# A change to a kernel

A Trainium2 kernel in raw Bass. Each change is traced through the code before it is run; then its result is given, and at the end why.

## The inputs

From the reference program:

~~~python
D_MODEL = 1024
BATCH = 1
SEQ = 256
DEPTH = 1
MEM_LEN = 256
D_RNN = D_MODEL
LRU_HEADS = 16
LRU_HEAD_DIM = D_RNN // LRU_HEADS
LRU_CONV = 4
LRU_C = 8.0
D_CONV = D_MODEL
CONF_KERNEL = 31
N_BRANCH = 2
D_IN = 2 * D_RNN + 2 * D_CONV + N_BRANCH * D_MODEL
XA_HEADS = 4
XA_HEAD_DIM = D_MODEL // XA_HEADS
N_EXPERTS = 32
TOP_K = 4
D_EXPERT = D_MODEL
SWIGLU_ALPHA = 1.702
SWIGLU_LIMIT = 7.0
MOE_BLOCK = 256
NORM_EPS = 1e-5
kernel_name = "hybrid_rglru_conformer_xattn_moe_encoder"
~~~

The reference program's inputs, by name, type and shape:

~~~text
x: float32 [1, 256, 1024]
mem: float32 [1, 256, 1024]
norm_mix_g: float32 [1, 1024]
w_in: float32 [1, 1024, 6144]
b_branch_gate: float32 [1, 2, 1024]
lru_conv_w: float32 [1, 4, 1024]
lru_conv_b: float32 [1, 1024]
lru_w_a: float32 [1, 2, 16, 64, 64]
lru_b_a: float32 [1, 2, 1024]
lru_w_i: float32 [1, 2, 16, 64, 64]
lru_b_i: float32 [1, 2, 1024]
lru_lambda: float32 [1, 2, 1024]
w_rnn_out: float32 [1, 1024, 1024]
conf_dw_w: float32 [1, 31, 1024]
conf_dw_b: float32 [1, 1024]
conf_ln_g: float32 [1, 1024]
conf_ln_b: float32 [1, 1024]
w_conf_out: float32 [1, 1024, 1024]
w_out: float32 [1, 1024, 1024]
norm_xa_g: float32 [1, 1024]
norm_mem_g: float32 [1, 1024]
xa_w_q: float32 [1, 1024, 1024]
xa_w_kv: float32 [1, 1024, 2048]
xa_w_o: float32 [1, 1024, 1024]
norm_ffn_g: float32 [1, 1024]
router_w: float32 [1, 1024, 32]
router_b: float32 [1, 32]
exp_w_up: float32 [1, 32, 1024, 2048]
exp_b_up: float32 [1, 32, 2048]
exp_w_down: float32 [1, 32, 1024, 1024]
exp_b_down: float32 [1, 32, 1024]
final_norm_g: float32 [1024]
~~~

## The kernel

This version passes the check below. Parts that the changes do not touch are left out, as marked.

~~~python
from contextlib import ExitStack
# ... lines 2 to 7 stand in the diff
ACT = mybir.ActivationFunctionType
AX = mybir.AxisListType
P = 128
D = 1024
KT = D // P
T = 256
TT = T // P
HEADS = 4
HD = D // HEADS
# ... lines 17 to 20 left out
SWIGLU_ALPHA, LIMIT = 1.702, 7.0
LRU_TAPS, CONF_TAPS = 4, 31
# ... lines 23 to 29 stand in the diff
CAP = 64
MAX_ROUNDS = T // CAP
JOBS_MAX = NE * MAX_ROUNDS
POS_W = NE * (MAX_ROUNDS + 1)
NBANK = 4
(P_MIX_G, P_LRU_CB, P_BA, P_BI, P_LAM, P_DW_B, P_LN_G, P_LN_B, P_XA_G, P_MEM_G, P_FFN_G, P_GATE_B,
# ... lines 36 to 47 stand in the diff
    + [("q", i) for i in range(4)]
    + [("score", h) for h in range(HEADS)]
    + [("probT", 0), ("probT", 1), ("attn", 0), ("probT", 2), ("attn", 1), ("probT", 3), ("attn", 2), ("attn", 3)]
    + [("o", i) for i in range(4)] + [("sum_xf", 0), ("gfin", 0), ("gfin", 1), ("logitT", 0), ("logit", 0)]
    + [("htok", i) for i in range(4)] + [("rank", 0), ("gateT", 0)]
)
# ... lines 54 to 59 stand in the diff
               "ga": (w_in, 4 * D), "gb": (w_in, 5 * D), "k": (w_kv, 0), "v": (w_kv, D),
               "ya": (w_rnn_out, 0), "yb": (w_conf_out, 0), "wo": (w_out, 0), "q": (w_q, 0),
               "o": (w_o, 0)}
    with ExitStack() as ctx:
        def sb(name, shape, dt=F32):
# ... lines 65 to 78 stand in the diff
        glu = act_tile("glu", T + CONF_TAPS - 1)
        cv = act_tile("cv")
# ... lines 81 to 86 stand in the diff
        lru_h = act_tile("lru_h")
        gate_a, gate_b = glu[:, :, 0:T], xr[:, :, 0:T]
# ... lines 89 to 95 stand in the diff
        ghot = sig[:, 1, T:2 * T].rearrange("p (t n e) -> p t n e", t=TT, n=TOP)
        par = sb("par", [P, KT, N_PAR])
        ident = sb("ident", [P, P])
        ones = sb("ones", [P, P])
        before = sb("before", [P, P])
        stat = sb("stat", [P, T])
        mstat = sb("mstat", [P, T])
        lam = sb("lam", [P, 7, KT, 2])
# ... lines 104 to 141 left out
        y_ps = ctx.enter_context(nc.psum_tensor("y_ps", [P, TT, D], F32))
        x_in, mem_in, par_in, lruw_in, router_in, gfin_in = map(sem, (
# ... lines 144 to 149 stand in the diff
        logitT_ready = sem("logitT_ready")
        x_sq, m_sq, ln_sq, x1_sq, xf_sq = map(sem, ("x_sq", "m_sq", "ln_sq", "x1_sq", "xf_sq"))
        var_ready, root_ready = sem("var_ready"), sem("root_ready")
        lam_abs, lam_exp, lam_ready = sem("lam_abs"), sem("lam_exp"), sem("lam_ready")
        h_ready, mem_ready = sem("h_ready"), sem("mem_ready")
        sig_ready, glu_ready, xr_ready, gl_ready, k_ready, v_ready = map(sem, (
            "sig_ready", "glu_ready", "xr_ready", "gl_ready", "k_ready", "v_ready"))
        conv_ready, xc_ready, centred, ln_ready, swish_ready = map(sem, (
            "conv_ready", "xc_ready", "centred", "ln_ready", "swish_ready"))
# ... lines 159 to 166 stand in the diff
        chunk_used, bias_in, bias_used = sem("chunk_used"), sem("bias_in"), sem("bias_used")
        pick_ready, wpickT_done, wpickT_ready, gathered, xtok_ready, xgT_done, xg_ready = map(sem, (
            "pick_ready", "wpickT_done", "wpickT_ready", "gathered", "xtok_ready", "xgT_done", "xg_ready"))
        gclip_ready, sigm_ready, act_ready, actT_done, actT_ready = map(sem, (
            "gclip_ready", "sigm_ready", "act_ready", "actT_done", "actT_ready"))
        job_out_ready, y_done, ysum_ready, yvar_ready, yroot_ready, y_ready, stored = map(sem, (
            "job_out_ready", "y_done", "ysum_ready", "yvar_ready", "yroot_ready", "y_ready", "stored"))
        gate_ready = sem("gate_ready")
        v_chain, uclip_ready, ug_ready = sem("v_chain"), sem("uclip_ready"), sem("ug_ready")
        bank_g, bank_u, bank_x, bank_a = bank
        def pair(x):
            return x[:].rearrange("p (m t) -> p m t", m=2)
        def ps(name, i=0):
            return bank[AT[(name, i)] % NBANK]
        def wait_product(eng, name, i=0):
            eng.wait_ge(product, AT[(name, i)] + 1)
# ... lines 183 to 185 left out
        for i in range(4):
            read.update({("cg", i): (sig_ready, i + 1), ("cv", i): (glu_ready, i + 1), ("xr", i): (xr_ready, i + 1),
                         ("gr", i): (gl_ready, i + 1), ("k", i): (k_ready, i + 1), ("v", i): (v_ready, i + 1),
# ... lines 189 to 211 stand in the diff
                    return w_up[e, P * s:P * (s + 1), :].rearrange("a p n -> p (a n)")
                k = 2 * (s - UP_CHUNKS)
                return w_down[e, P * k:P * (k + 2), :].rearrange("a (k p) n -> p (a k) n", p=P)
            def expert_slot(s):
# ... lines 216 to 236 stand in the diff
                first = sp.snap((((r + 3) >> 2) + 1) & 1)
                base = sp.snap(r * NE)
                with sp.Fori(first, NE) as e:
                    job = sp.snap(base + e)
                    sp.wait_ge(bias_used, job)
                    sp.dma_start(bup_row, b_up[bass.ds(e, 1), :]).then_inc(bias_in, 16)
                    for s in range(SLOTS):
                        sp.wait_ge(chunk_used, job * SLOTS + (s + 1))
                        sp.dma_start(expert_slot(s), expert_source(bass.ds(e, 1), s)).then_inc(loaded[s], 16)
# ... lines 246 to 250 left out
        def _(pool):
# ... lines 252 to 259 left out
            pool.iota(iota_i[:], pattern=[[1, P]], base=0, channel_multiplier=0).then_inc(consts, 1)
            pool.memset(glu[:, :, 0:CONF_LEFT], 0.0).then_inc(consts, 1)
# ... lines 262 to 267 stand in the diff
            a.dma_start(par[:], par_d).then_inc(par_in, 16)
            a.dma_start(memT, memT_d).then_inc(mem_in, 16)
            a.wait_ge(zeroed, 1)
            for d in range(2):
                for g, w in enumerate((lru_w_a, lru_w_i)):
                    for odd in range(2):
                        src = w[d].rearrange("(m o) i j -> o i m j", o=2)[odd]
                        a.dma_start(lru_gate_w[64 * odd:64 * odd + 64, 2 * d + g, :, 64 * odd:64 * odd + 64],
                                    src).then_inc(lruw_in, 16)
            a.dma_start(router[:], router_w.rearrange("(k p) e -> p k e", p=P)).then_inc(router_in, 16)
            a.dma_start(rb_row[:], router_b).then_inc(router_in, 16)
            a.dma_start(bd_sb[:], b_down).then_inc(router_in, 16)
# ... lines 280 to 305 stand in the diff
            def copy_v(i):
                wait_product(a, "v", i)
                a.activation(val[:, :, COLS * i:COLS * (i + 1)], pair(ps("v", i)), ACT.Copy).then_inc(v_ready, 1)
            def lru_sigmoids(d):
                for i in range(4):
                    for name, bias, dst in (("ra", P_BA, lru_a), ("ri", P_BI, lru_u)):
                        wait_product(a, f"{name}{d}", i)
                        for m in range(2):
                            a.activation(dst[:, 2 * i + m, :], ps(f"{name}{d}", i)[:, m * T:(m + 1) * T], ACT.Sigmoid,
                                         bias=par[:, 2 * i + m, bias + d:bias + d + 1]).then_inc(lru_gates, 1)
            def lru_coefficients(d):
                a.wait_ge(lru_gates, 16 * (d + 1))
                for m in range(KT):
                    a.activation(lru_t[:, m, :], lru_a[:, m, :], ACT.Tanh, scale=lam[:, 5, m, d:d + 1])
# ... lines 320 to 325 stand in the diff
                                 ACT.Sqrt).then_inc(lru_root, 1)
            def merge_gate(name, col, dst):
                for i in range(4):
                    wait_product(a, name, i)
# ... lines 330 to 354 stand in the diff
                a.activation(lru_a[:, 2 * i:2 * i + 2, :], xT[:, 2 * i:2 * i + 2, :], ACT.Square).then_inc(done, 1)
            for i in range(4):
# ... lines 357 to 365 stand in the diff
                a.wait_ge(smax_ready, h + 1)
                for t in range(TT):
                    a.activation(prob[:, h, t, :], ps("score", h)[:, t * T:(t + 1) * T], ACT.Exp,
                                 bias=sm[:, 1, h, t:t + 1], scale=HD ** -0.5,
                                 accum_out=sm[:, 2, h, t:t + 1]).then_inc(sexp_ready, 1)
            for name, i in (("probT", 0), ("probT", 1), ("attn", 0), ("probT", 2), ("attn", 1), ("probT", 3),
                            ("attn", 2), ("attn", 3)):
                wait_product(a, name, i)
# ... lines 374 to 380 stand in the diff
            for i in range(2):
                wait_product(a, "gfin", i)
                a.activation(gfin[:, 512 * i:512 * (i + 1)], ps("gfin", i)[:], ACT.Copy).then_inc(gfin_ready, 1)
            wait_product(a, "logitT")
            a.activation(lgT, ps("logitT")[:, 0:T], ACT.Copy).then_inc(logitT_ready, 1)
            for i in range(4):
                wait_product(a, "htok", i)
                a.activation(h_tok[:, i // 2, 512 * (i % 2):512 * (i % 2) + 512], ps("htok", i)[:],
                             ACT.Copy).then_inc(htok_ready, 1)
# ... lines 390 to 419 left out
        def _(pe):
            def product_bank(name, i=0):
                n = AT[(name, i)]
                if n >= NBANK:
                    pe.wait_ge(*read[PRODUCTS[n - NBANK]])
                return bank[n % NBANK]
            def sum_channels(name, src, start_wait):
                dst = product_bank(name)
                for s, v in start_wait:
                    pe.wait_ge(s, v)
                for k in range(KT):
                    last = nc.tensor.matmul(dst[:, 0:T], ones[:], src[:, k, :], start=k == 0, stop=k == KT - 1)
                last.then_inc(product, 1)
            def project(name, i, src, token_major=False, arrives=None):
                n = CHUNK_AT[(name, i)]
                dst = product_bank(name, i)
                w = pre_slot[n % PRE_SLOTS]
                pe.wait_ge(pre_loaded[n % PRE_SLOTS], 16 * (n // PRE_SLOTS + 1))
                for m in range(2):
                    for k in range(KT):
                        if arrives and m == 0:
                            pe.wait_ge(*arrives(k))
                        if token_major:
                            lhsT, rhs = src[:, k, m * P:(m + 1) * P], w[:, k, :]
                        else:
# ... lines 445 to 460 stand in the diff
                    for g, name in enumerate((f"ra{d}", f"ri{d}")):
                        dst = product_bank(name, i)
                        for m in range(2):
                            last = nc.tensor.matmul(dst[:, m * T:(m + 1) * T], lru_gate_w[:, 2 * d + g, 2 * i + m, :],
                                                    xc[:, 2 * i + m, :], start=True, stop=True)
                        last.then_inc(product, 1)
# ... lines 467 to 493 stand in the diff
                for t in range(TT):
                    for k in range(2):
                        last = nc.tensor.matmul(dst[:, t * T:(t + 1) * T], qT[:, 2 * h + k, t * P:(t + 1) * P],
                                                keyT[:, 2 * h + k, :], start=k == 0, stop=k == 1)
                last.then_inc(product, 1)
            def transpose_prob(h):
                dst = product_bank("probT", h)
                pe.wait_ge(prob_ready, h + 1)
# ... lines 502 to 506 left out
            def attend(h):
# ... lines 508 to 513 left out
                last.then_inc(product, 1)
            transpose_prob(0)
            for h in range(HEADS):
                if h + 1 < HEADS:
# ... lines 518 to 524 stand in the diff
                    last = nc.tensor.matmul(y_ps[:, t, k * P:(k + 1) * P], xT[:, k, t * P:(t + 1) * P], ident[:],
                                            start=k % 4 == 0, stop=False, skip_group_check=True)
            last.then_inc(chunk_used, SLOTS)
            pe.wait_ge(gfin_in, 16)
            for i in range(2):
                nc.tensor.matmul(product_bank("gfin", i)[:], ones[0:1, :], gfin_row[:, 512 * i:512 * (i + 1)],
                                 start=True, stop=True).then_inc(product, 1)
# ... lines 532 to 585 left out
            with pe.Fori(0, jobs) as j:
# ... lines 587 to 615 left out
                for k in range(KT):
# ... lines 617 to 619 left out
                    for half in range(2):
                        col = D * (k % 2) + 512 * half
# ... lines 622 to 642 left out
        def _(v):
            done = [0]
            def step(ins, lag=0):
                done[0] += 1
                ins.then_inc(v_chain, 1)
                if done[0] > lag:
                    v.wait_ge(v_chain, done[0] - lag)
            def variance(name, buf):
                wait_product(v, name)
                nc.vector.tensor_scalar(buf[:], ps(name)[:, 0:T], 1.0 / D, EPS, ALU.mult, ALU.add).then_inc(var_ready, 1)
# ... lines 653 to 658 stand in the diff
                                                   ALU.mult, ALU.mult).then_inc(ready, 1)
# ... lines 660 to 662 left out
            step(nc.vector.tensor_tensor(iota_c[:], iota_f[:], iota_c[:], ALU.subtract))
            step(nc.vector.tensor_scalar(roff[:], iota_f[:, 0:MAX_ROUNDS + 1], -float(CAP), -1.0, ALU.mult, ALU.add))
# ... lines 665 to 676 stand in the diff
            step(nc.vector.tensor_scalar(lam[:, 2], lam[:, 1], 2.0, None, ALU.add))
            step(nc.vector.reciprocal(lam[:, 2], lam[:, 2]))
# ... lines 679 to 689 left out
            def conv(dst, src, taps, w_col, b_col, m0, ready):
                for tap in range(taps):
                    for m in (m0, m0 + 1):
# ... lines 693 to 697 left out
                        else:
                            ins = nc.vector.scalar_tensor_tensor(dst[:, m, :], x, w, dst[:, m, :], ALU.mult, ALU.add)
                        if tap == taps - 1 and m == m0 + 1:
                            ins.then_inc(ready, 1)
                        else:
                            step(ins, lag=1)
            for i in range(4):
                wait_product(v, "cv", i)
                v.wait_ge(sig_ready, i + 1)
                nc.vector.tensor_tensor(glu[:, 2 * i:2 * i + 2, CONF_LEFT:CONF_LEFT + T], pair(ps("cv", i)),
# ... lines 708 to 713 stand in the diff
            wait_product(v, "ln_mean")
            nc.vector.tensor_scalar(mstat[:], ps("ln_mean")[:, 0:T], 1.0 / D, None, ALU.mult).then_inc(mean_read, 1)
            v.wait_ge(mean_read, 1)
            v.wait_ge(conv_ready, 4)
            spread = lambda s: s[:].rearrange("p (a t) -> p a t", a=1).to_broadcast([P, KT, T])
            nc.vector.tensor_tensor(cv[:], cv[:], spread(mstat), ALU.subtract).then_inc(centred, 1)
            v.wait_ge(xc_ready, 4)
            def lru(d):
                for i in range(4):
                    pr = slice(2 * i, 2 * i + 2)
                    tmp = sig[:, i % 2].rearrange("p (m t) -> p m t", m=2)
# ... lines 725 to 732 left out
                for i in range(4):
                    pr = slice(2 * i, 2 * i + 2)
                    v.wait_ge(lru_root, 4 * d + i + 1)
                    step(nc.vector.tensor_tensor(lru_u[:, pr, :], lru_u[:, pr, :], lru_t[:, pr, :], ALU.mult))
                    for m in (2 * i, 2 * i + 1):
# ... lines 738 to 740 left out
                        nc.vector.tensor_tensor_scan(dst, c, u, 0.0, ALU.mult, ALU.add).then_inc(lru_scanned, 1)
            lru(0)
            variance("ln_var", stat)
# ... lines 744 to 754 stand in the diff
                v.wait_ge(mgate_ready, 10 + 2 * i)
                nc.vector.tensor_tensor(gate_b[:, pr, :], pair(ps("yb", i)), gate_b[:, pr, :], ALU.mult).then_inc(yb_read, 1)
# ... lines 757 to 775 stand in the diff
                nc.vector.tensor_scalar(sm[:, 1, h, :], sm[:, 0, h, :], -HD ** -0.5, None, ALU.mult).then_inc(smax_ready, 1)
            for h in range(HEADS):
                v.wait_ge(sexp_ready, 2 * h + 2)
                step(nc.vector.reciprocal(sm[:, 3, h, :], sm[:, 2, h, :]))
                for t in range(TT):
                    ins = nc.vector.tensor_scalar(prob[:, h, t, :], prob[:, h, t, :], sm[:, 3, h, t:t + 1], None, ALU.mult)
                    if t == 0:
# ... lines 783 to 788 stand in the diff
            rms(hT, xT, stat, P_FFN_G, h_ready)
            wait_product(v, "logit")
            parts = ps("logit")[:, 0:TT * P].rearrange("p (t c e) -> p t e c", t=TT, c=4)
            nc.vector.reduce_sum(lg[:], parts, AX.X).then_inc(logit_read, 1)
# ... lines 793 to 795 left out
            v.wait_ge(v_chain, done[0])
# ... lines 797 to 866 left out
def kernel(**inputs):
# ... lines 868 to 874 left out
    par = np.ascontiguousarray(np.concatenate(rows, axis=0).reshape(N_PAR, KT, P).transpose(2, 1, 0))
# ... lines 876 to 888 left out
~~~

## The check

Each version is built for the chip and then run in the instruction-level simulator with its race detector on. The run must end, and the outputs must be finite and agree with the reference within bounds. A version can fail by a data race, a semaphore race, a deadlock, NaN or inf, wrong values, a read of memory that it has not written, or a refusal by the build. The simulator fills memory that was never written with NaN and refuses most reads of bytes that still belong to an earlier tile.

## Change 1, to the kernel above

~~~diff
--- before.py
+++ after.py
@@ -2,6 +2,7 @@
 import concourse.bass as bass
 from concourse import mybir
 F32 = mybir.dt.float32
+F32R = mybir.dt.float32r
 I32 = mybir.dt.int32
 U32 = mybir.dt.uint32
 ALU = mybir.AluOpType
@@ -23,7 +24,8 @@
 LRU_LEFT, CONF_LEFT = 2, 15
 CHUNK = 2048
 COLS = CHUNK // KT
-PRE_SLOTS = 4
+PRE_SLOTS = 3
+SPLIT_BUFS = 2
 UP_CHUNKS = KT
 DOWN_CHUNKS = KT // 2
 SLOTS = UP_CHUNKS + DOWN_CHUNKS
@@ -36,12 +38,12 @@
  P_LRU_W, P_DW_W, N_PAR) = (0, 1, 2, 4, 6, 8, 9, 10, 11, 12, 13, 14, 16, 20, 51)
 WEIGHTED = ("cg", "cv", "xr", "gr", "k", "v", "ga", "gb", "ya", "yb", "wo", "q", "o")
 PRODUCTS = (
-    [("sum_x2", 0), ("sum_m2", 0)]
-    + [(n, i) for i in range(4) for n in ("cg", "cv", "xr", "gr")]
-    + [("k", i) for i in range(4)]
+    [("sum_x2", 0)] + [(n, 0) for n in ("cg", "cv", "xr", "gr")] + [("sum_m2", 0)]
+    + [(n, i) for i in range(1, 4) for n in ("cg", "cv", "xr", "gr")]
+    + [("k", i) for i in range(4)] + [("ga", 0)]
     + [("ln_mean", 0)] + [(n, i) for i in range(4) for n in ("ra0", "ri0")]
-    + [("ga", 0), ("ln_var", 0), ("ga", 1), ("ga", 2), ("ga", 3)]
-    + [(n, i) for i in range(4) for n in ("ra1", "ri1")] + [("gb", i) for i in range(4)]
+    + [("ga", 1), ("ln_var", 0), ("ga", 2), ("ga", 3)] + [("gb", i) for i in range(4)]
+    + [(n, i) for i in range(4) for n in ("ra1", "ri1")]
     + [("yb", i) for i in range(4)] + [("ya", i) for i in range(4)]
     + [("v", 0)]
     + [("wo", i) for i in range(4)] + [("v", 1), ("sum_x1", 0), ("v", 2), ("v", 3)]
@@ -54,6 +56,8 @@
 AT = {name: i for i, name in enumerate(PRODUCTS)}
 CHUNKS = [x for x in PRODUCTS if x[0] in WEIGHTED]
 CHUNK_AT = {name: i for i, name in enumerate(CHUNKS)}
+SPLIT = [x for x in CHUNKS if x[0] not in ("k", "v")]
+SPLIT_AT = {name: i for i, name in enumerate(SPLIT)}
 def encoder_kernel(nc, xT_d, memT_d, par_d, w_in, lru_w_a, lru_w_i, w_rnn_out, w_conf_out, w_out,
                    w_q, w_kv, w_o, router_w, router_b, w_up, b_up, w_down, b_down, g_final, out):
     sources = {"xr": (w_in, 0), "gr": (w_in, D), "cv": (w_in, 2 * D), "cg": (w_in, 3 * D),
@@ -65,14 +69,21 @@
             return ctx.enter_context(nc.sbuf_tensor(name, shape, dt))
         def sem(name):
             return ctx.enter_context(nc.semaphore(name))
+        def split_tile(name, shape, over):
+            return nc.alloc_sbuf_tensor_at(name, shape, F32R, offset=over)
+        place = {}
+        place["ring"] = nc.sbuf_base
         ring = sb("ring", [P, SLOTS, CHUNK])
+        w_hi = split_tile("w_hi", [P, SPLIT_BUFS, KT, COLS], place["ring"])
+        w_lo = split_tile("w_lo", [P, SPLIT_BUFS, KT, COLS], place["ring"] + SPLIT_BUFS * CHUNK * 4)
         lru_gate_w = ring[:, 4:6, :].rearrange("p s (a m n) -> p (s a) m n", m=KT, n=P)
         memT = ring[:, 6, :].rearrange("p (k t) -> p k t", k=KT)
-        lru_t = ring[:, 3, :].rearrange("p (k t) -> p k t", k=KT)
+        lru_t = ring[:, 8, :].rearrange("p (k t) -> p k t", k=KT)
         xc = ring[:, 7, :].rearrange("p (k t) -> p k t", k=KT)
         pre_slot = [ring[:, SLOTS - PRE_SLOTS + i, :].rearrange("p (k n) -> p k n", k=KT)
                     for i in range(PRE_SLOTS)]
         def act_tile(name, width=T):
+            place[name] = nc.sbuf_base
             return sb(name, [P, KT, width])
         xT = act_tile("xT")
         hT = act_tile("hT")
@@ -81,6 +92,7 @@
         xr = act_tile("xr", T + LRU_TAPS - 1)
         gl = act_tile("gl")
         keyT = act_tile("keyT")
+        place["val"] = nc.sbuf_base
         val = sb("val", [P, TT, D])
         lru_a = act_tile("lru_a")
         lru_u = act_tile("lru_u")
@@ -89,7 +101,12 @@
         qT = lru_a
         prob = lru_u[:, :, :].rearrange("p (h t) m -> p h t m", h=HEADS)
         probT = lru_h[:, :, :].rearrange("p (h t) m -> p h t m", h=HEADS)
-        attnT = gl
+        x_tile = lambda name, over: split_tile(name, [P, KT, T], place[over])
+        x_hi = x_tile("x_hi", "hT")
+        h1_lo, lru_hi, lru_lo = x_tile("h1_lo", "val"), x_tile("lru_hi", "lru_a"), x_tile("lru_lo", "lru_u")
+        mid_lo, attn_lo = x_tile("mid_lo", "lru_h"), x_tile("attn_lo", "gl")
+        h1_parts, swish_parts, lru_parts = (x_hi, h1_lo), (x_hi, h1_lo), (lru_hi, lru_lo)
+        merged_parts, h2_parts, attn_parts = (x_hi, mid_lo), (x_hi, mid_lo), (x_hi, attn_lo)
         sig = sb("sig", [P, 2, 2 * T])
         lgT = sig[:, 0, 0:T]
         hot = sig[:, 1, 0:T].rearrange("p (t n e) -> p t n e", t=TT, n=TOP)
@@ -144,6 +161,12 @@
             "x_in", "mem_in", "par_in", "lruw_in", "router_in", "gfin_in"))
         zeroed, consts = sem("zeroed"), sem("consts")
         pre_loaded = [sem(f"pre_loaded{i}") for i in range(PRE_SLOTS)]
+        w_hi_ready = [sem(f"w_hi_ready{b}") for b in range(SPLIT_BUFS)]
+        w_lo_ready = [sem(f"w_lo_ready{b}") for b in range(SPLIT_BUFS)]
+        h1_hi, h1_done, h2_hi, h2_done, sw_hi, sw_done = map(sem, (
+            "h1_hi", "h1_lo_ready", "h2_hi", "h2_lo_ready", "swish_hi", "swish_lo_ready"))
+        lr_hi, lr_done, mg_hi, mg_done, at_hi, at_done = map(sem, (
+            "lru_hi_ready", "lru_lo_ready", "merged_hi", "merged_lo_ready", "attn_hi", "attn_lo_ready"))
         product = sem("product")
         mean_read, logit_read, rank_read, yb_read, ya_read = map(sem, (
             "mean_read", "logit_read", "rank_read", "yb_read", "ya_read"))
@@ -159,8 +182,8 @@
         lru_gates, lru_exp, lru_sq, lru_root, lru_scanned, lru_ready = map(sem, (
             "lru_gates", "lru_exp", "lru_sq", "lru_root", "lru_scanned", "lru_ready"))
         mgate_ready, merged, x1_ready, xf_ready = map(sem, ("mgate_ready", "merged", "x1_ready", "xf_ready"))
-        q_ready, smax_ready, sexp_ready, prob_ready, probT_ready, attn_ready = map(sem, (
-            "q_ready", "smax_ready", "sexp_ready", "prob_ready", "probT_ready", "attn_ready"))
+        q_ready, smax_ready, sexp_ready, prob_ready, probT_ready = map(sem, (
+            "q_ready", "smax_ready", "sexp_ready", "prob_ready", "probT_ready"))
         top_ready, texp_ready, mask_ready, count_ready, htok_ready, gateT_ready, gfin_ready = map(sem, (
             "top_ready", "texp_ready", "mask_ready", "count_ready", "htok_ready", "gateT_ready", "gfin_ready"))
         loaded = [sem(f"loaded{s}") for s in range(SLOTS)]
@@ -189,23 +212,38 @@
                          ("ga", i): (mgate_ready, 2 * i + 2), ("gb", i): (mgate_ready, 2 * i + 10),
                          ("yb", i): (yb_read, i + 1), ("ya", i): (ya_read, i + 1), ("wo", i): (x1_ready, i + 1),
                          ("q", i): (q_ready, i + 1), ("score", i): (sexp_ready, 2 * i + 2),
-                         ("probT", i): (probT_ready, i + 1), ("attn", i): (attn_ready, i + 1),
+                         ("probT", i): (probT_ready, i + 1), ("attn", i): (at_done, i + 1),
                          ("o", i): (xf_ready, i + 1), ("htok", i): (htok_ready, i + 1)})
             for d in range(2):
                 read.update({(f"ra{d}", i): (lru_gates, 16 * d + 4 * i + 2),
                              (f"ri{d}", i): (lru_gates, 16 * d + 4 * i + 4)})
         for i in range(2):
             read[("gfin", i)] = (gfin_ready, i + 1)
+        HALF = KT // 2
+        def split_w_hi(eng, copy, name, i):
+            s, n = SPLIT_AT[(name, i)], CHUNK_AT[(name, i)]
+            b = s % SPLIT_BUFS
+            eng.wait_ge(pre_loaded[n % PRE_SLOTS], 16 * (n // PRE_SLOTS + 1))
+            if s >= SPLIT_BUFS:
+                wait_product(eng, *SPLIT[s - SPLIT_BUFS])
+            for ks in (slice(0, HALF), slice(HALF, KT)):
+                copy(w_hi[:, b, ks, :], pre_slot[n % PRE_SLOTS][:, ks, :]).then_inc(w_hi_ready[b], 1)
         block = ctx.enter_context(nc.Block())
         @block.sync
         def _(sp):
             sp.dma_start(xT[:], xT_d).then_inc(x_in, 16)
+            def former_used(n):
+                if CHUNKS[n] in SPLIT_AT:
+                    s = SPLIT_AT[CHUNKS[n]]
+                    sp.wait_ge(w_lo_ready[s % SPLIT_BUFS], 2 * (s // SPLIT_BUFS) + 2)
+                else:
+                    wait_product(sp, *CHUNKS[n])
             def load_projection(n):
                 name, i = CHUNKS[n]
                 w, col = sources[name]
                 src = w[:, col + COLS * i:col + COLS * (i + 1)].rearrange("(k p) n -> p k n", p=P)
                 if n >= PRE_SLOTS:
-                    wait_product(sp, *CHUNKS[n - PRE_SLOTS])
+                    former_used(n - PRE_SLOTS)
                 sp.dma_start(pre_slot[n % PRE_SLOTS], src).then_inc(pre_loaded[n % PRE_SLOTS], 16)
             def expert_source(e, s):
                 if s < UP_CHUNKS:
@@ -216,21 +254,23 @@
                 return ring[:, s, :] if s < UP_CHUNKS else ring[:, s, :].rearrange("p (k n) -> p k n", k=2)
             for n in range(len(CHUNKS)):
                 load_projection(n)
-                if n == CHUNK_AT[("ga", 0)]:
-                    for s in range(3):
-                        sp.dma_start(expert_slot(s), expert_source(slice(0, 1), s)).then_inc(loaded[s], 16)
                 if n == CHUNK_AT[("wo", 3)]:
                     wait_product(sp, "ri1", 3)
                     sp.wait_ge(lru_ready, 1)
-                    for s in (3, 4, 5, 7):
+                    for s in (4, 5, 7, 8):
                         sp.dma_start(expert_slot(s), expert_source(slice(0, 1), s)).then_inc(loaded[s], 16)
             wait_product(sp, "v", 3)
             sp.dma_start(expert_slot(6), expert_source(slice(0, 1), 6)).then_inc(loaded[6], 16)
             wait_product(sp, "attn", 3)
             sp.dma_start(bup_row, b_up[0:1, :]).then_inc(bias_in, 16)
-            wait_product(sp, *CHUNKS[-1])
-            for s in range(8, SLOTS):
-                sp.dma_start(expert_slot(s), expert_source(slice(0, 1), s)).then_inc(loaded[s], 16)
+            for n in range(len(CHUNKS) - PRE_SLOTS, len(CHUNKS)):
+                former_used(n)
+                slot = SLOTS - PRE_SLOTS + n % PRE_SLOTS
+                sp.dma_start(expert_slot(slot), expert_source(slice(0, 1), slot)).then_inc(loaded[slot], 16)
+            for b in range(SPLIT_BUFS):
+                wait_product(sp, *SPLIT[len(SPLIT) - SPLIT_BUFS + b])
+                for slot in (b, SPLIT_BUFS + b):
+                    sp.dma_start(expert_slot(slot), expert_source(slice(0, 1), slot)).then_inc(loaded[slot], 16)
             sp.wait_ge(count_ready, 2)
             rounds = sp.value_load(n_i[0:1, 1:2], min_val=1, max_val=MAX_ROUNDS)
             with sp.Fori(0, rounds) as r:
@@ -262,6 +302,14 @@
             pool.memset(glu[:, :, CONF_LEFT + T:], 0.0).then_inc(consts, 1)
             pool.memset(xr[:, :, 0:LRU_LEFT], 0.0).then_inc(consts, 1)
             pool.memset(xr[:, :, LRU_LEFT + T:], 0.0).then_inc(consts, 1)
+            for s, chunk in enumerate(SPLIT):
+                b, n = s % SPLIT_BUFS, CHUNK_AT[chunk]
+                if s >= SPLIT_BUFS:
+                    wait_product(pool, *SPLIT[s - SPLIT_BUFS])
+                for half, ks in enumerate((slice(0, HALF), slice(HALF, KT))):
+                    pool.wait_ge(w_hi_ready[b], 2 * (s // SPLIT_BUFS) + half + 1)
+                    pool.tensor_tensor(w_lo[:, b, ks, :], pre_slot[n % PRE_SLOTS][:, ks, :], w_hi[:, b, ks, :],
+                                       ALU.subtract).then_inc(w_lo_ready[b], 1)
         CONSTS = 9
         @block.scalar
         def _(a):
@@ -280,26 +328,42 @@
             def root(n, buf):
                 a.wait_ge(var_ready, n)
                 a.activation(buf[:], buf[:], ACT.Sqrt).then_inc(root_ready, 1)
+            def split_w(name, i):
+                split_w_hi(a, lambda dst, src: a.activation(dst, src, ACT.Copy), name, i)
+            def split_x(src, ready, done, start=0, step=1):
+                for n in range(KT // step):
+                    a.wait_ge(ready, start + n + 1)
+                    ks = slice(n * step, (n + 1) * step)
+                    a.activation(x_hi[:, ks, :], src[:, ks, :], ACT.Copy).then_inc(done, 1)
             a.wait_ge(x_in, 16)
             a.activation(lru_a[:], xT[:], ACT.Square).then_inc(x_sq, 1)
+            split_w("cg", 0)
+            root(1, stat)
+            split_x(lru_h, h_ready, h1_hi)
+            split_w("cv", 0)
             a.wait_ge(mem_in, 16)
             a.activation(lru_u[:], memT, ACT.Square).then_inc(m_sq, 1)
-            root(1, stat)
-            root(2, mstat)
             a.wait_ge(lam_abs, 1)
             a.activation(lam[:, 1], lam[:, 0], ACT.Exp).then_inc(lam_exp, 1)
             a.wait_ge(consts, CONSTS)
             for i in range(4):
+                split_w("xr", i)
                 wait_product(a, "cg", i)
                 if i >= 2:
                     a.wait_ge(glu_ready, i - 1)
                 a.activation(sig[:, i % 2], ps("cg", i)[:], ACT.Sigmoid).then_inc(sig_ready, 1)
+                split_w("gr", i)
+                after = [("cg", i + 1), ("cv", i + 1)] if i < 3 else [("ga", 0), ("ga", 1)]
+                split_w(*after[0])
                 wait_product(a, "xr", i)
                 a.activation(xr[:, 2 * i:2 * i + 2, LRU_LEFT:LRU_LEFT + T], pair(ps("xr", i)),
                              ACT.Copy).then_inc(xr_ready, 1)
+                split_w(*after[1])
                 wait_product(a, "gr", i)
                 a.activation(gl[:, 2 * i:2 * i + 2, :], pair(ps("gr", i)),
                              ACT.Gelu_apprx_tanh).then_inc(gl_ready, 1)
+                if i == 0:
+                    root(2, mstat)
             for i in range(4):
                 wait_product(a, "k", i)
                 a.activation(keyT[:, 2 * i:2 * i + 2, :], pair(ps("k", i)), ACT.Copy).then_inc(k_ready, 1)
@@ -320,6 +384,96 @@
                 for m in range(KT):
                     a.activation(lru_a[:, m, :], lru_a[:, m, :], ACT.Exp,
                                  scale=lam[:, 6, m, d:d + 1]).then_inc(lru_exp, 1)
+                if d:
+                    split_w("yb", 2)
+                for i in range(4):
+                    a.wait_ge(lru_sq, 4 * d + i + 1)
+                    a.activation(lru_t[:, 2 * i:2 * i + 2, :], lru_t[:, 2 * i:2 * i + 2, :],
+                                 ACT.Sqrt).then_inc(lru_root, 1)
+            def merge_gate(name, i, col, dst):
+                wait_product(a, name, i)
+                for m in range(2):
+                    a.activation(dst[:, 2 * i + m, :], ps(name, i)[:, m * T:(m + 1) * T], ACT.Sigmoid,
+                                 bias=par[:, 2 * i + m, col:col + 1]).then_inc(mgate_ready, 1)
+            def copy_v(i):
+                wait_product(a, "v", i)
+                a.activation(val[:, :, COLS * i:COLS * (i + 1)], pair(ps("v", i)), ACT.Copy).then_inc(v_ready, 1)
+            def lru_sigmoids(d):
+                for i in range(4):
+                    for name, bias, dst in (("ra", P_BA, lru_a), ("ri", P_BI, lru_u)):
+                        wait_product(a, f"{name}{d}", i)
+                        for m in range(2):
+                            a.activation(dst[:, 2 * i + m, :], ps(f"{name}{d}", i)[:, m * T:(m + 1) * T], ACT.Sigmoid,
+                                         bias=par[:, 2 * i + m, bias + d:bias + d + 1]).then_inc(lru_gates, 1)
+            def lru_coefficients(d):
+                a.wait_ge(lru_gates, 16 * (d + 1))
+                for m in range(KT):
+                    a.activation(lru_t[:, m, :], lru_a[:, m, :], ACT.Tanh, scale=lam[:, 5, m, d:d + 1])
+                for m in range(KT):
+                    a.activation(lru_a[:, m, :], lru_a[:, m, :], ACT.Exp,
+                                 scale=lam[:, 6, m, d:d + 1]).then_inc(lru_exp, 1)
+                if d:
+                    split_w("yb", 2)
+                for i in range(4):
+                    a.wait_ge(lru_sq, 4 * d + i + 1)
+                    a.activation(lru_t[:, 2 * i:2 * i + 2, :], lru_t[:, 2 * i:2 * i + 2, :],
+                                 ACT.Sqrt).then_inc(lru_root, 1)
+            def merge_gate(name, i, col, dst):
+                wait_product(a, name, i)
+                for m in range(2):
+                    a.activation(dst[:, 2 * i + m, :], ps(name, i)[:, m * T:(m + 1) * T], ACT.Sigmoid,
+                                 bias=par[:, 2 * i + m, col:col + 1]).then_inc(mgate_ready, 1)
+            a.wait_ge(lam_ready, 1)
+            split_w("ga", 2)
+            lru_sigmoids(0)
+            a.wait_ge(centred, 1)
+            a.activation(lru_h[:], cv[:], ACT.Square).then_inc(ln_sq, 1)
+            split_w("ga", 3)
+            lru_coefficients(0)
+            a.wait_ge(conv_ready, 4)
+            a.wait_ge(xc_ready, 4)
+            merge_gate("ga", 0, P_GATE_B, gate_a)
+            merge_gate("ga", 1, P_GATE_B, gate_a)
+            split_w("gb", 0)
+            merge_gate("ga", 2, P_GATE_B, gate_a)
+            split_w("gb", 1)
+            merge_gate("ga", 3, P_GATE_B, gate_a)
+            root(3, stat)
+            for i in range(4):
+                split_w(*((("gb", 2), ("gb", 3), ("yb", 0), ("yb", 1))[i]))
+                merge_gate("gb", i, P_GATE_B + 1, gate_b)
+            a.wait_ge(ln_ready, 1)
+            for m in range(KT):
+                a.activation(cv[:, m, :], cv[:, m, :], ACT.Silu, bias=par[:, m, P_LN_B:P_LN_B + 1],
+                             scale=par[:, m, P_LN_G:P_LN_G + 1]).then_inc(swish_ready, 1)
+            a.wait_ge(lru_scanned, KT)
+            lru_sigmoids(1)
+            lru_coefficients(1)
+            split_w("yb", 3)
+            for i in range(4):
+                a.wait_ge(lru_ready, i + 1)
+                a.activation(lru_hi[:, 2 * i:2 * i + 2, :], gl[:, 2 * i:2 * i + 2, :], ACT.Copy).then_inc(lr_hi, 1)
+            split_w("ya", 0)
+            split_w("ya", 1)
+            def copy_v(i):
+                wait_product(a, "v", i)
+                a.activation(val[:, :, COLS * i:COLS * (i + 1)], pair(ps("v", i)), ACT.Copy).then_inc(v_ready, 1)
+            def lru_sigmoids(d):
+                for i in range(4):
+                    for name, bias, dst in (("ra", P_BA, lru_a), ("ri", P_BI, lru_u)):
+                        wait_product(a, f"{name}{d}", i)
+                        for m in range(2):
+                            a.activation(dst[:, 2 * i + m, :], ps(f"{name}{d}", i)[:, m * T:(m + 1) * T], ACT.Sigmoid,
+                                         bias=par[:, 2 * i + m, bias + d:bias + d + 1]).then_inc(lru_gates, 1)
+            def lru_coefficients(d):
+                a.wait_ge(lru_gates, 16 * (d + 1))
+                for m in range(KT):
+                    a.activation(lru_t[:, m, :], lru_a[:, m, :], ACT.Tanh, scale=lam[:, 5, m, d:d + 1])
+                for m in range(KT):
+                    a.activation(lru_a[:, m, :], lru_a[:, m, :], ACT.Exp,
+                                 scale=lam[:, 6, m, d:d + 1]).then_inc(lru_exp, 1)
+                if d:
+                    split_w("yb", 2)
                 for i in range(4):
                     a.wait_ge(lru_sq, 4 * d + i + 1)
                     a.activation(lru_t[:, 2 * i:2 * i + 2, :], lru_t[:, 2 * i:2 * i + 2, :],
@@ -330,25 +484,9 @@
                     for m in range(2):
                         a.activation(dst[:, 2 * i + m, :], ps(name, i)[:, m * T:(m + 1) * T], ACT.Sigmoid,
                                      bias=par[:, 2 * i + m, col:col + 1]).then_inc(mgate_ready, 1)
-            a.wait_ge(lam_ready, 1)
-            lru_sigmoids(0)
-            a.wait_ge(centred, 1)
-            a.activation(lru_h[:], cv[:], ACT.Square).then_inc(ln_sq, 1)
-            lru_coefficients(0)
-            root(3, stat)
-            a.wait_ge(conv_ready, 4)
-            merge_gate("ga", P_GATE_B, gate_a)
-            a.wait_ge(lru_scanned, KT)
-            lru_sigmoids(1)
-            a.wait_ge(ln_ready, 1)
-            for m in range(KT):
-                a.activation(cv[:, m, :], cv[:, m, :], ACT.Silu, bias=par[:, m, P_LN_B:P_LN_B + 1],
-                             scale=par[:, m, P_LN_G:P_LN_G + 1]).then_inc(swish_ready, 1)
-            lru_coefficients(1)
-            a.wait_ge(xc_ready, 4)
-            merge_gate("gb", P_GATE_B + 1, gate_b)
             wait_product(a, "yb", 3)
             a.dma_start(gfin_row, g_final).then_inc(gfin_in, 16)
+            split_x(gate_a, merged, mg_hi, step=2)
             copy_v(0)
             def squares(i, ready, done):
                 a.wait_ge(ready, i + 1)
@@ -357,9 +495,11 @@
                 squares(i, x1_ready, x1_sq)
             copy_v(1)
             root(4, stat)
+            split_x(lru_u, h_ready, h2_hi, start=KT)
             copy_v(2)
             copy_v(3)
             for i in range(4):
+                split_w(*((("q", 2), ("q", 3), ("o", 0), ("o", 1))[i]))
                 wait_product(a, "q", i)
                 a.activation(qT[:, 2 * i:2 * i + 2, :], pair(ps("q", i)), ACT.Copy).then_inc(q_ready, 1)
             for h in range(HEADS):
@@ -374,7 +514,7 @@
                 if name == "probT":
                     a.activation(probT[:, i, :, :], pair(ps(name, i)), ACT.Copy).then_inc(probT_ready, 1)
                 else:
-                    a.activation(attnT[:, 2 * i:2 * i + 2, :], pair(ps(name, i)), ACT.Copy).then_inc(attn_ready, 1)
+                    a.activation(x_hi[:, 2 * i:2 * i + 2, :], pair(ps(name, i)), ACT.Copy).then_inc(at_hi, 1)
             for i in range(4):
                 squares(i, xf_ready, xf_sq)
             root(5, stat)
@@ -445,16 +585,34 @@
                             lhsT, rhs = w[:, k, m * P:(m + 1) * P], src[:, k, :]
                         last = nc.tensor.matmul(dst[:, m * T:(m + 1) * T], lhsT, rhs, start=k == 0, stop=k == KT - 1)
                 last.then_inc(product, 1)
+            def project_parts(name, i, parts, arrives=None):
+                dst = product_bank(name, i)
+                s = SPLIT_AT[(name, i)]
+                b = s % SPLIT_BUFS
+                hi, lo = parts
+                for m in range(2):
+                    for k in range(KT):
+                        if m == 0 and k % HALF == 0:
+                            pe.wait_ge(w_lo_ready[b], 2 * (s // SPLIT_BUFS) + k // HALF + 1)
+                        if arrives and m == 0:
+                            pe.wait_ge(*arrives(k))
+                        cols = slice(m * P, (m + 1) * P)
+                        d = dst[:, m * T:(m + 1) * T]
+                        nc.tensor.matmul(d, w_hi[:, b, k, cols], hi[:, k, :], start=k == 0, stop=False)
+                        nc.tensor.matmul(d, w_lo[:, b, k, cols], hi[:, k, :], start=False, stop=False)
+                        last = nc.tensor.matmul(d, w_hi[:, b, k, cols], lo[:, k, :], start=False, stop=k == KT - 1)
+                last.then_inc(product, 1)
             pe.wait_ge(consts, CONSTS)
             sum_channels("sum_x2", lru_a, [(x_sq, 1)])
-            sum_channels("sum_m2", lru_u, [(m_sq, 1)])
-            for i in range(4):
-                project("cg", i, hT, arrives=(lambda k: (h_ready, k + 1)) if i == 0 else None)
-                project("cv", i, hT)
-                project("xr", i, hT)
-                project("gr", i, hT)
+            for i in range(4):
+                for name in ("cg", "cv", "xr", "gr"):
+                    project_parts(name, i, h1_parts,
+                                  arrives=(lambda k: (h1_done, k + 1)) if (name, i) == ("cg", 0) else None)
+                if i == 0:
+                    sum_channels("sum_m2", lru_u, [(m_sq, 1)])
             for i in range(4):
                 project("k", i, memT, arrives=(lambda k: (mem_ready, k + 1)) if i == 0 else None)
+            project_parts("ga", 0, h1_parts)
             sum_channels("ln_mean", cv, [(conv_ready, 4)])
             def lru_gates_of(d):
                 for i in range(4):
@@ -467,27 +625,26 @@
             pe.wait_ge(lruw_in, 16 * 8)
             pe.wait_ge(xc_ready, 4)
             lru_gates_of(0)
-            project("ga", 0, hT)
+            project_parts("ga", 1, h1_parts)
             sum_channels("ln_var", lru_h, [(ln_sq, 1)])
-            for i in range(1, 4):
-                project("ga", i, hT)
+            for i in range(2, 4):
+                project_parts("ga", i, h1_parts)
+            for i in range(4):
+                project_parts("gb", i, h1_parts)
             lru_gates_of(1)
             for i in range(4):
-                project("gb", i, hT)
-            for i in range(4):
-                project("yb", i, cv, arrives=(lambda k: (swish_ready, k + 1)) if i == 0 else None)
-            pe.wait_ge(lru_ready, 1)
-            for i in range(4):
-                project("ya", i, gl)
+                project_parts("yb", i, swish_parts, arrives=(lambda k: (sw_done, k + 1)) if i == 0 else None)
+            for i in range(4):
+                project_parts("ya", i, lru_parts, arrives=(lambda k: (lr_done, k // 2 + 1)) if i == 0 else None)
             project("v", 0, memT, token_major=True)
             for i in range(4):
-                project("wo", i, gate_a, arrives=(lambda k: (merged, k // 2 + 1)) if i == 0 else None)
+                project_parts("wo", i, merged_parts, arrives=(lambda k: (mg_done, k // 2 + 1)) if i == 0 else None)
             project("v", 1, memT, token_major=True)
             sum_channels("sum_x1", lru_a, [(x1_sq, 4)])
             for i in range(2, 4):
                 project("v", i, memT, token_major=True)
             for i in range(4):
-                project("q", i, hT, arrives=(lambda k: (h_ready, KT + k + 1)) if i == 0 else None)
+                project_parts("q", i, h2_parts, arrives=(lambda k: (h2_done, k + 1)) if i == 0 else None)
             for h in range(HEADS):
                 dst = product_bank("score", h)
                 pe.wait_ge(q_ready, h + 1)
@@ -518,7 +675,7 @@
                     transpose_prob(h + 1)
                 attend(h)
             for i in range(4):
-                project("o", i, attnT, arrives=(lambda k: (attn_ready, k // 2 + 1)) if i == 0 else None)
+                project_parts("o", i, attn_parts, arrives=(lambda k: (at_done, k // 2 + 1)) if i == 0 else None)
             sum_channels("sum_xf", lru_a, [(xf_sq, 4)])
             for t in range(TT):
                 for k in range(KT):
@@ -653,6 +810,18 @@
             def inverse_root(n, buf):
                 v.wait_ge(root_ready, n)
                 step(nc.vector.reciprocal(buf[:], buf[:]))
+            def split_w(name, i):
+                split_w_hi(v, nc.vector.tensor_copy, name, i)
+            def lo_part(lo, src, hi, ks, hi_ready, done):
+                v.wait_ge(*hi_ready)
+                nc.vector.tensor_tensor(lo[:, ks, :], src, hi[:, ks, :], ALU.subtract).then_inc(done, 1)
+            def rms_parts(tmp, src, buf, col, parts, hi_ready, done):
+                for k in range(KT + 1):
+                    if k < KT:
+                        nc.vector.scalar_tensor_tensor(tmp[:, k, :], src[:, k, :], par[:, k, col:col + 1], buf[:],
+                                                       ALU.mult, ALU.mult).then_inc(h_ready, 1)
+                    if k > 0:
+                        lo_part(parts[1], tmp[:, k - 1:k, :], parts[0], slice(k - 1, k), (hi_ready, k), done)
             def rms(dst, src, buf, col, ready):
                 for k in range(KT):
                     nc.vector.scalar_tensor_tensor(dst[:, k, :], src[:, k, :], par[:, k, col:col + 1], buf[:],
@@ -665,12 +834,8 @@
             v.wait_ge(x_in, 16)
             v.wait_ge(par_in, 16)
             variance("sum_x2", stat)
-            variance("sum_m2", mstat)
             inverse_root(1, stat)
-            rms(hT, xT, stat, P_MIX_G, h_ready)
-            inverse_root(2, mstat)
-            v.wait_ge(mem_in, 16)
-            rms(memT, memT, mstat, P_MEM_G, mem_ready)
+            rms_parts(lru_h, xT, stat, P_MIX_G, h1_parts, h1_hi, h1_done)
             lam_in = par[:, :, P_LAM:P_LAM + 2]
             nc.vector.scalar_tensor_tensor(lam[:, 0], lam_in, -1.0, lam_in, ALU.mult, ALU.min).then_inc(lam_abs, 1)
             v.wait_ge(lam_exp, 1)
@@ -708,6 +873,11 @@
                                         sig[:, i % 2].rearrange("p (m t) -> p m t", m=2), ALU.mult).then_inc(glu_ready, 1)
                 v.wait_ge(glu_ready, i + 1)
                 conv(cv, glu, CONF_TAPS, P_DW_W, P_DW_B, 2 * i, conv_ready)
+                if i == 0:
+                    variance("sum_m2", mstat)
+                    inverse_root(2, mstat)
+                    v.wait_ge(mem_in, 16)
+                    rms(memT, memT, mstat, P_MEM_G, mem_ready)
             for i in range(4):
                 v.wait_ge(xr_ready, i + 1)
                 conv(xc, xr, LRU_TAPS, P_LRU_W, P_LRU_CB, 2 * i, xc_ready)
@@ -744,11 +914,23 @@
             inverse_root(3, stat)
             v.wait_ge(centred, 1)
             nc.vector.tensor_tensor(cv[:], cv[:], spread(stat), ALU.mult).then_inc(ln_ready, 1)
+            wait_product(v, "gb", 3)
+            for k in range(KT):
+                v.wait_ge(swish_ready, k + 1)
+                nc.vector.tensor_copy(x_hi[:, k, :], cv[:, k, :]).then_inc(sw_hi, 1)
+                if k > 0:
+                    lo_part(h1_lo, cv[:, k - 1:k, :], x_hi, slice(k - 1, k), (sw_hi, k), sw_done)
+            lo_part(h1_lo, cv[:, KT - 1:KT, :], x_hi, slice(KT - 1, KT), (sw_hi, KT), sw_done)
             lru(1)
             v.wait_ge(lru_scanned, 2 * KT)
-            step(nc.vector.tensor_tensor(lru_h[:], lru_h[:], lru_t, ALU.add))
             v.wait_ge(gl_ready, 4)
-            nc.vector.tensor_tensor(gl[:], gl[:], lru_h[:], ALU.mult).then_inc(lru_ready, 1)
+            for i in range(5):
+                pr, before_pr = slice(2 * i, 2 * i + 2), slice(2 * i - 2, 2 * i)
+                if i < 4:
+                    step(nc.vector.tensor_tensor(lru_h[:, pr, :], lru_h[:, pr, :], lru_t[:, pr, :], ALU.add))
+                    nc.vector.tensor_tensor(gl[:, pr, :], gl[:, pr, :], lru_h[:, pr, :], ALU.mult).then_inc(lru_ready, 1)
+                if i > 0:
+                    lo_part(lru_lo, gl[:, before_pr, :], lru_hi, before_pr, (lr_hi, i), lr_done)
             for i in range(4):
                 pr = slice(2 * i, 2 * i + 2)
                 wait_product(v, "yb", i)
@@ -757,19 +939,24 @@
             for i in range(4):
                 pr = slice(2 * i, 2 * i + 2)
                 wait_product(v, "ya", i)
+                split_w(*SPLIT[SPLIT_AT[("ya", i)] + SPLIT_BUFS])
                 nc.vector.tensor_tensor(gate_a[:, pr, :], pair(ps("ya", i)), gate_a[:, pr, :], ALU.mult).then_inc(ya_read, 1)
                 v.wait_ge(ya_read, i + 1)
                 v.wait_ge(yb_read, i + 1)
                 nc.vector.tensor_tensor(gate_a[:, pr, :], gate_a[:, pr, :], gate_b[:, pr, :], ALU.add).then_inc(merged, 1)
+                lo_part(mid_lo, gate_a[:, pr, :], x_hi, pr, (mg_hi, i + 1), mg_done)
             def residual(name, ready):
                 for i in range(4):
                     pr = slice(2 * i, 2 * i + 2)
                     wait_product(v, name, i)
                     nc.vector.tensor_tensor(xT[:, pr, :], pair(ps(name, i)), xT[:, pr, :], ALU.add).then_inc(ready, 1)
+                    s = SPLIT_AT[(name, i)] + SPLIT_BUFS
+                    if s < len(SPLIT):
+                        split_w(*SPLIT[s])
             residual("wo", x1_ready)
             variance("sum_x1", stat)
             inverse_root(4, stat)
-            rms(hT, xT, stat, P_XA_G, h_ready)
+            rms_parts(lru_u, xT, stat, P_XA_G, h2_parts, h2_hi, h2_done)
             for h in range(HEADS):
                 wait_product(v, "score", h)
                 step(nc.vector.reduce_max(sm[:, 0, h, :], pair(ps("score", h)), AX.X))
@@ -783,6 +970,9 @@
                         step(ins)
                     else:
                         ins.then_inc(prob_ready, 1)
+            for i in range(4):
+                pr = slice(2 * i, 2 * i + 2)
+                lo_part(attn_lo, pair(ps("attn", i)), x_hi, pr, (at_hi, i + 1), at_done)
             residual("o", xf_ready)
             variance("sum_xf", stat)
             inverse_root(5, stat)
~~~

### Trace

1. The diff, in order.
 - Constants: adds F32R; `PRE_SLOTS` goes from 4 to 3; `SPLIT_BUFS = 2`.
 - `PRODUCTS`: moves `sum_m2` after the first group, `("ga", 0)` before `ln_mean`, and `gb` before `ra1`. `AT`, hence the bank `AT % NBANK` of some products, shifts. Adds `SPLIT` and `SPLIT_AT`.
 - Tiles: `w_hi` over ring slots 0-1, `w_lo` over 2-3, `lru_t` to slot 8, `pre_slot` at 9-11. F32R tiles lie over hT, val, lru_a, lru_u, lru_h and gl.
 - Semaphores: `w_hi_ready`, `w_lo_ready` and twelve hi/done ones; `attn_ready` goes.
 - `read`: `attn` now uses `at_done`. `split_w_hi` is new.
 - sync: `former_used`, and a new expert preload order.
 - Pool: a loop writing `w_lo`.
 - ACT: splits between the old work, repeated helper definitions, `merge_gate` taking one index.
 - PE: `project_parts`, in a new order.
 - DVE: `rms_parts`, `lo_part`, splits, and pairwise `lru_ready`.

2. Ring slots. 12 slots: w_hi 0,1; w_lo 2,3; lru_gate_w 4,5; memT 6; xc 7; lru_t 8; pre 9,10,11. Nothing overlaps. The expert preload covers 4,5,7,8, then 6, then 9-11, then 0,2,1,3: all twelve once.

3. Does `sp.wait_ge(lru_ready, 1)` free slot 8 too early, now that `lru_ready` climbs to 4? The wait follows the load of wo3, whose `former_used` is wo0, so w_lo of wo0 has been written. Its w_hi comes from DVE at ya2 (`SPLIT_AT[("ya", 2)] + 2`), after the pairwise loop. Each `lru_t` add there is a `step` with lag 0, so DVE has waited on `v_chain` for its completion. This closes through DVE, Pool and sync.

4. Is every split chunk split exactly once, in order? `SPLIT` has 44 entries.
 - ACT: cg0, cv0; then xr_i, gr_i and the next pair, ending with ga0, ga1; then ga2, ga3, gb0-3, yb0, yb1, yb2 (inside `lru_coefficients(1)`), yb3, ya0, ya1.
 - DVE: ya2, ya3, wo0, wo1 in the ya loop; wo2, wo3, q0, q1 in `residual("wo")`.
 - ACT: q2, q3, o0, o1. DVE: o2, o3.
 
 The sum is 44. Each split s waits for product s-2, and that product's PE instructions waited on `w_lo_ready`. Increments of one `w_hi_ready[b]` from ACT and DVE are therefore ordered behind Pool's wait. This closes.

5. Do the repeated definitions on ACT change a call? The third `merge_gate`, the one with `(name, col, dst)`, is bound after the last `merge_gate` call, and the later `copy_v` is the same text. The body that runs is the one beginning `a.wait_ge(lam_ready, 1)`. Harmless.

6. Operands. F32R tiles are written by ACT, DVE and Pool, and w_lo's operands are all in SBUF, so Pool does not touch PSUM, which the Trainium skill forbids. `lo_part(attn_lo, pair(ps("attn", i)), ...)` has one PSUM input on DVE, within the one allowed. x_hi and lo have the F32R dtype matching w_hi/w_lo in `project_parts`. Whether the builder objects to the overlaid allocations does not show in the printed lines.

7. Bank order, by number. `product_bank` waits `pe.wait_ge(*read[PRODUCTS[n - NBANK]])` with NBANK 4. The indices are sum_x2 0; cg0..gr0 1-4; sum_m2 5; group 1 at 6-9; group 2 at 10-13; group 3 at 14-17; k 18-21; ga0 22; ln_mean 23; ra0_0 24; ri0_0 25; ra0_1 26; ri0_1 27; up to ri0_3 at 31; ga1 32.

8. First trip. cg0 (1) needs w_lo of cg0 and h1_done; ACT splits cg0, takes `root(1)` and runs `split_x`, the last fed by DVE's `rms_parts`. cv0, xr0 and gr0 follow; gr0 (4) takes bank 0 after `variance("sum_x2")`. ACT's split of cg1 waits for product xr0, and that of cv1 for gr0; both have free banks. `root(2)` waits for DVE's `variance("sum_m2")` after conv 0, which needs product 5, issued after gr0; it progresses.

9. Last trip, i = 3. Does ACT block at the split of ga0 before reading xr3? ga0 is chunk 20 and its load waits for chunk 17, k1, product 19. k1's bank was cv3's (15), read by DVE through `glu_ready`; k0's was cg3's (14), read by the sigmoid already issued. memT was ready after conv 0. So k1 finishes and ga0 loads. ga1 (chunk 21) waits for k2 (20), whose bank was xr3's (16), copied just before. Then gr3 is read and k3 (21) proceeds. This closes.

10. Next on PE: `project_parts("ga", 0, h1_parts)` in bank 22 % 4 = 2, after k0 is copied. Then ln_mean in bank 3, and `lru_gates_of(0)`: ra0_0 (24, bank 0, after k2 is read), ri0_0 (25, bank 1, after k3), then ra0_1 (26, bank 2). Who has read bank 2? `PRODUCTS[22]` is ("ga", 0), and `read` gives `("ga", i): (mgate_ready, 2 * i + 2)`, so PE waits for `mgate_ready` >= 2.

11. Who raises `mgate_ready`? The printed increments are all in `merge_gate` on ACT: `ACT.Sigmoid, bias=... .then_inc(mgate_ready, 1)`. ACT's order after the k copies is `split_w("ga", 2)`, `lru_sigmoids(0)`, the wait on `centred`, the Square, `split_w("ga", 3)`, `lru_coefficients(0)`, and only then `merge_gate("ga", 0, P_GATE_B, gate_a)`.

12. Can ACT leave `lru_sigmoids(0)` first? At i = 0 it waits for `product` >= 25 and >= 26 and finishes. At i = 1 it calls `wait_product(a, "ra0", 1)`, that is `product` >= 27, which only ra0_1 on PE supplies. PE stands before ra0_1 waiting for `mgate_ready` 2. ACT cannot pass to `merge_gate`, because its queue is in order and the wait stands ahead. Each waits on the other.

13. Is there a way out? No other engine shows an increment of `mgate_ready`, and DVE only waits on it. `product` is incremented in PE's order. Before the change ga0 followed ri0_3, so ra0_1's predecessor four back was a k product. Moving ga0 ahead without moving its reader created the cycle.

14. Remaining places. With `gb` now before `ra1`, ACT runs `merge_gate("gb", i)` before `lru_sigmoids(1)`, so that order agrees. ga1 (32) is read after `lru_sigmoids(0)`, and ln_var (33) through DVE; no second cycle shows there.

15. Weighing. Slot reuse and split order close, and no earlier race was found on the path to ra0_1. The cycle of steps 10-12 is met on every schedule: PE before ra0_1 needs `mgate_ready` 2, and ACT before the gate needs ra0_1's product. The forecast is a deadlock; an earlier refusal by the builder is the smaller alternative.

Verdict before the run: it deadlocks (chance of passing: 3 in 100).

### Result

The version was refused by the build.

~~~text
AssertionError: SBUF tensor w_hi_49 offset=16481 not aligned to 32
  line 1076, in kernel: encoder_kernel(nc, *aps, out)
  line 77, in encoder_kernel: w_hi = split_tile("w_hi", [P, SPLIT_BUFS, KT, COLS], place["ring"])
  line 73, in split_tile: return nc.alloc_sbuf_tensor_at(name, shape, F32R, offset=over)
~~~

## Trying a fix

The message refuses `w_hi` in `split_tile`: its offset, 16481, is not a multiple of 32. The change set `place["ring"] = nc.sbuf_base` before `ring` is allocated, so the value is the allocator's unrounded end. 16481 is 515 * 32 + 1; the next multiple is 16512, where `ring` likely starts. `w_lo` inherits the odd offset, since 16384 is a multiple of 32. The bases taken in `act_tile` and for `val` have the same slip in form. A repair has to supply the rounded start, so that each F32R tile lies exactly over its buffer; rounding where the base is read does that. Steps 10 to 12 of the trace found a second fault behind the refusal: `ga0` is read only after `lru_sigmoids(0)`. Its `merge_gate` therefore moves ahead, together with the `conv_ready` wait that frees `glu` for `gate_a`.

~~~diff
--- before.py
+++ after.py
@@ -72,6 +72,8 @@
         def split_tile(name, shape, over):
             return nc.alloc_sbuf_tensor_at(name, shape, F32R, offset=over)
+        def next_base():
+            return (nc.sbuf_base + 31) // 32 * 32
         place = {}
-        place["ring"] = nc.sbuf_base
+        place["ring"] = next_base()
         ring = sb("ring", [P, SLOTS, CHUNK])
         w_hi = split_tile("w_hi", [P, SPLIT_BUFS, KT, COLS], place["ring"])
@@ -84,5 +86,5 @@
                     for i in range(PRE_SLOTS)]
         def act_tile(name, width=T):
-            place[name] = nc.sbuf_base
+            place[name] = next_base()
             return sb(name, [P, KT, width])
         xT = act_tile("xT")
@@ -93,5 +95,5 @@
         gl = act_tile("gl")
         keyT = act_tile("keyT")
-        place["val"] = nc.sbuf_base
+        place["val"] = next_base()
         val = sb("val", [P, TT, D])
         lru_a = act_tile("lru_a")
@@ -426,4 +428,6 @@
             a.wait_ge(lam_ready, 1)
             split_w("ga", 2)
+            a.wait_ge(conv_ready, 4)
+            merge_gate("ga", 0, P_GATE_B, gate_a)
             lru_sigmoids(0)
             a.wait_ge(centred, 1)
@@ -431,7 +435,5 @@
             split_w("ga", 3)
             lru_coefficients(0)
-            a.wait_ge(conv_ready, 4)
             a.wait_ge(xc_ready, 4)
-            merge_gate("ga", 0, P_GATE_B, gate_a)
             merge_gate("ga", 1, P_GATE_B, gate_a)
             split_w("gb", 0)
~~~

The overlays start at multiples of 32, and the later printed tile sizes keep that alignment. If the allocator rounds the same way, they cover their buffers exactly. `ga0` needs only the k copies and its split, and `conv_ready` 4 needs nothing from the gates, so `mgate_ready` reaches 2 before `ra0_1` needs it. Other counts keep their order. The risks are a different rounding by the allocator, an objection to F32R operands, or a race in a left-out line. Chance of passing: 70 in 100.

The patched version passed the check.

The run confirms that the build accepts the rounded offsets and that the whole patched version passes; it was not run on a chip. The patch cures the fault for the check. The `ga0` hunk was not tested alone, and the cycle that it removes rests on the code. The earlier `conv_ready` wait adds no order that `lru_sigmoids(0)` lacked: its first product, `ra0_0`, follows `ln_mean` on PE, which already waits for `conv_ready` 4. That `ring` starts at the rounded value remains likely, as the tries say, because the allocator's own rounding is not printed.

## Why change 1 failed

The rule that decides the case comes from the message: `alloc_sbuf_tensor_at` asserts that the offset it is given is aligned, and `split_tile` hands it over as it stands. Before the change the printed SBUF tiles came from `sb`, which takes no offset, so the allocator placed them.

The second fault has its own rule. Where a bank's former product is read on an in-order queue, that read has to stand before any wait on that queue for a product that PE issues only after the bank is free. The old order of `PRODUCTS` kept to it, because the product four before `ra0_1` was `k3`, which ACT copied before `lru_sigmoids(0)`.

On a chip. The build refuses this version, so no program exists and nothing reaches a chip.

The trace in hindsight. Step 6 left the deciding question open. It said "Whether the builder objects to the overlaid allocations does not show in the printed lines" and went on, without testing the offset expression. Printed there were `place["ring"] = nc.sbuf_base`, read before the allocation it was meant to name, and `offset=over`, passed through unrounded. Nothing printed made that base a multiple of anything, so the question of alignment was open at once. The value and the 32-byte rule appear only in the message. Step 2 went wrong where it placed w_hi in slots 0-1 and w_lo in slots 2-3: it did not check that the recorded base is where the ring begins, and at 16481 the build refuses w_hi.

The cycle of steps 10 to 13 stands on the code, though no run shows it, since the build stopped the failing version first. The patched version does not have it. Step 15 and the verdict named the wrong failure: they ranked that deadlock first although a build check precedes any run.

To carry over. When a change places tiles at an explicit offset taken from an allocator's running base, check that the offset is rounded to the required alignment (32 here, by the message) and is where the overlaid tile really starts, before tracing anything that runs.
